# A change to a kernel

A Trainium2 kernel in raw Bass. Each change is traced through the code before it is run; then its result is given, and at the end why.

## The inputs

From the reference program:

~~~python
D_MODEL = 2048
BATCH = 1
SEQ = 256
DEPTH = 1
MIX_WIDTH = D_MODEL
MLA_WIDTH = D_MODEL // 2
HGRN_WIDTH = MIX_WIDTH - MLA_WIDTH
MLA_HEADS = 8
MLA_V_DIM = MLA_WIDTH // MLA_HEADS
MLA_NOPE_DIM = 128
MLA_ROPE_DIM = 64
MLA_Q_RANK = D_MODEL // 4
MLA_KV_RANK = D_MODEL // 8
ROPE_BASE = 10000.0
Q_BLOCK = 128
HGRN_HEADS = 8
HGRN_KEY_DIM = 128
HGRN_VAL_DIM = HGRN_WIDTH // HGRN_HEADS
HGRN_QK_WIDTH = HGRN_HEADS * HGRN_KEY_DIM
HGRN_CHUNK = 64
D_FF = 4 * D_MODEL
NORM_EPS = 1e-6
N_MOD = 6
IN_WIDTH = MLA_Q_RANK + MLA_KV_RANK + MLA_ROPE_DIM + 3 * HGRN_QK_WIDTH + 2 * HGRN_WIDTH
GRID_W = 64
WIN_R = 8
WIN_C = 16
ATTN_HEADS = 8
HEAD_DIM = 128
D_ATTN = ATTN_HEADS * HEAD_DIM
D_CONV = D_MODEL // 2
CONV_WIDTH = 31
CONV_PAD = CONV_WIDTH // 2
D_FF_2 = -(-8 * D_MODEL // (3 * 256)) * 256
EPS = 1e-6
IN_SPLITS = [D_ATTN, D_ATTN, D_ATTN, D_CONV, D_CONV, D_MODEL, D_MODEL]
N_IN = sum(IN_SPLITS)
_drawn_inputs = setup_inputs
def setup_inputs(seed=0):
    out = dict(first_inputs(seed))
    for name, value in second_inputs(seed + 1).items():
        if name != "x":
            out[name + "_2"] = value
    return out
def setup_inputs(seed=0):
    import zlib
    import numpy as np
    out = dict(_drawn_inputs(seed))
    spreads = {}
    factors = {'post_mix_g': 2.77,
     'pre_mlp_g': 2.831,
     'post_mlp_g': 2.819,
     'q_norm_g': 8.0,
     'kv_norm_g': 5.683,
     'hgrn_norm_g': 12.739,
     'hgrn_lb_logits_fwd': 3.093,
     'hgrn_lb_logits_bwd': 3.414,
     'rpb_2': 2.677,
     'conv_ln_b_2': 3.74,
     'b_dw_2': 2.782}
    for name, (base, spread) in spreads.items():
        noise = np.random.default_rng([zlib.crc32(name.encode()), seed]).standard_normal(out[name].shape)
        drawn = base * np.exp(spread * noise) if base else spread * noise
        out[name] = __import__('jax').numpy.asarray(drawn.astype(out[name].dtype))
    for name, factor in factors.items():
        out[name] = (out[name] * factor).astype(out[name].dtype)
    return out
~~~

## The kernel

This version passes the check below. Parts that the changes do not touch are left out, as marked.

~~~python
from contextlib import ExitStack
import numpy as np
import concourse.bass as bass
from concourse import mybir
F32 = mybir.dt.float32
F32R = mybir.dt.float32r
I32 = mybir.dt.int32
U8 = mybir.dt.uint8
ALU = mybir.AluOpType
ACT = mybir.ActivationFunctionType
AX = mybir.AxisListType
P = 128
T = 256
D = 2048
DT = D // P
# ... lines 16 to 19 left out
NW = 512
# ... lines 21 to 34 left out
GRID_W, WIN_C, WIN_R, GRID_ROWS = 64, 16, 8, 4
RPB_H, RPB_W = 2 * WIN_R - 1, 2 * WIN_C - 1
TAPS = 31
PAD = TAPS // 2
# ... lines 39 to 78 left out
        later, earlier = blocks[:, 1].ravel()[None], blocks[:, 0].ravel()[None]
# ... lines 80 to 132 left out
def build(nc, d, out):
    ctx = ExitStack()
    with ctx:
        at = [-(-nc.sbuf_base // 32) * 32]
        SBUF_END = nc.sbuf_usable_end
        def place(name, shape, dt, offset=None):
            size = int(np.prod(shape[1:])) * {F32: 4, F32R: 4, I32: 4, U8: 1}[dt]
            size = -(-size // 32) * 32
            if offset is None:
# ... lines 142 to 145 left out
        def sem(name):
            return ctx.enter_context(nc.semaphore(name))
# ... lines 148 to 155 left out
        acts = place("acts", [P, DT, 2, T], F32R)
# ... lines 157 to 167 left out
        ring = place("ring", [P, 4, T], F32)
# ... lines 169 to 172 left out
        square = ring[:, 0:2, :].rearrange("p k t -> p (k t)")
# ... lines 174 to 183 left out
        ps = ctx.enter_context(nc.psum_tensor("ps", [P, 8, 512], F32))
# ... lines 185 to 218 left out
        kr = ring[:, 2, :]
# ... lines 220 to 231 left out
        bias = place("bias", [P, 2, HEADS, GRID_ROWS, GRID_W], F32, big + 72 * size_tile)
# ... lines 233 to 250 left out
        in_q = lin(w_in, acts, width=NW, step=NW, kind="tokens_raw", out=q_tok)
        in_kv = lin(w_in, acts, col0=Q_RANK, width=KV_RANK + ROPE, step=NW, kind="tokens_raw", out=kv_tok)
        l_q, l_f, l_b, l_g = (lin(w_in, acts, col0=832 + 1024 * i, out=o)
                              for i, o in ((0, hq), (1, hf), (2, hb), (4, hg)))
        l_v = lin(w_in, acts, col0=832 + 3 * 1024, width=NW, step=NW, kind="tokens_raw",
# ... lines 256 to 261 left out
        w_or = lin(d["w_out"][0], acts[:, HEADS:], row_tile=HEADS, row_tiles=HEADS, width=NW, step=NW,
                   kind="tokens_add")
        up = [lin(d["w_up"][0], acts, col0=h * D_FF // 2, out=ff1, kind="relu2", tmp=tmp1 if h else tmp_up)
# ... lines 265 to 267 left out
        in_2 = lin(d["w_in_2"][0], acts, out=pr2)
        in_v = lin(d["w_in_2"][0], acts, col0=2 * HEADS * P, width=NW, step=NW, kind="tokens_raw",
                   out=v2_tok[:].rearrange("p s h d -> p s (h d)"))
        att_o = lin(d["w_attn_o_2"][0], heads_2, row_tiles=8, out=gate2[:, 0:16, :], kind="gated", tmp=tmp2)
        conv_o = lin(d["w_conv_o_2"][0], acts[:, 8:16], row_tiles=8, out=gate2[:, 0:16, :],
                     kind="gated_add", tmp=tmp2)
        out_2 = lin(d["w_out_2"][0], acts, width=NW, step=NW, kind="tokens")
        gate_l = lin(d["w_gate_up_2"][0], acts, out=None, kind="gate", tmp=tmp3)
        up_l = lin(d["w_gate_up_2"][0], acts, col0=ug, out=ff2, kind="up", tmp=tmp3)
# ... lines 277 to 282 left out
            Phase("ukv", 1, [(ukv, i, 0) for i in range(HEADS)]),
            Phase("in_f", 1, [(x, i, 0) for x in (l_f, l_b, l_q) for i in range(4)],
                  sides(gate_a[15:32] + shift_m, sorted([*range(4), *range(9, 48), 33, 35, 36, 40, 41, 43]))),
            Phase("in_hg", 1, [(l_g, i, 0) for i in range(4)], sides(scale_m[0:6], range(1, 7))),
            Phase("w_oa", 1, [(w_oa, i, 0) for i in range(4)], sides(scale_m[6:22], sorted([*range(4, 16), 5, 6, 8, 9]))),
            Phase("w_or", 1, [(w_or, i, 0) for i in range(4)], sides(scale_m[22:32], range(10))),
            Phase("up_0", 8, [(up[0], 0, 2), (up[0], 1, 2)], sides([(5, r, i) for r in range(2) for i in range(2)], (1, 3, 5, 7))),
            Phase("down_0", 1, [(down[0], i, 0) for i in range(4)]),
            Phase("up_1", 8, [(up[1], 0, 2), (up[1], 1, 2)]),
            Phase("down_1", 1, [(down[1], i, 0) for i in range(4)]),
            Phase("in_c", 4, [(in_2, 12, 2), (in_2, 13, 2)]),
            Phase("in_qk", 4, [(in_2, 0, 2), (in_2, 1, 2)]),
            Phase("in_v2", 1, [(in_v, i, 0) for i in range(2)]),
            Phase("in_g", 1, [(in_2, 20 + i, 0) for i in range(16)]),
            Phase("att_o", 1, [(att_o, i, 0) for i in range(panels)]),
            Phase("conv_o", 1, [(conv_o, i, 0) for i in range(panels)]),
            Phase("out_2", 1, [(out_2, i, 0) for i in range(4)]),
            Phase("gate_up", D_FF2 // CW, [(gate_l, 0, 1), (up_l, 0, 1)]),
            Phase("down_2", 1, [(down2, i, 0) for i in range(D // NW)]),
        ], uses=[0] * SLOTS)
        plan_sides(phases)
        by_name = {ph.name: ph for ph in phases}
        landed = [sem(f"landed{s}") for s in range(SLOTS)]
        first_landed = [sem(f"first_landed{s}") for s in range(SLOTS)]
        hi_ready = sem("hi_ready")
        lo_ready = sem("lo_ready")
        chunk_used = sem("chunk_used")
        half_ready = sem("half_ready")
        summed = sem("summed")
        scale_used, shift_used, gains_ready = sem("scale_used"), sem("shift_used"), sem("gains_ready")
        row_out = sem("row_out")
        mod_landed = [sem(f"mod_landed{s}") for s in range(MOD_SLOTS)]
# ... lines 315 to 320 stand in the diff
        def chunk_seq(ph, it, j):
            return ph.chunk0 + it * ph.n_chunks + j
        def freed(ph, it, j, first):
            if j >= SLOTS:
                return chunk_seq(ph, it, j - SLOTS) + 1
            if first:
                before = ph.last_before[j % SLOTS]
                return None if before is None else before + 1
            return chunk_seq(ph, it - 1, max(i for i in range(ph.n_chunks) if i % SLOTS == j % SLOTS)) + 1
        IDLE_BANK = 2 * ((by_name["w_or"].panel0 + 2) % 2)
        def panel_seq(ph, it, b):
            return ph.panel0 + it * ph.n_panels + b
        def piece_seq(ph, it, n):
            return ph.piece0 + it * len(ph.side) + n
        def pieces_at(ph, j):
            return [(n, *piece) for n, (at_chunk, *piece) in enumerate(ph.side) if at_chunk == j]
        def side_all(name):
            ph = by_name[name]
            return ph.piece0 + len(ph.side) * ph.iters
        def opening_slot(n, section):
            slot = 2 * (n % 2) + 1 - section
            return (mod_more, slot, more_landed[slot]) if n % 4 >= 2 else (mod_w, slot, mod_landed[slot])
        def half_seq(ph, it, b):
            return ph.half0 + it * ph.n_panels + b
        def extra_seq(ph, it, b):
            return ph.extra0 + it * ph.n_extra + sum(EXTRA[x.kind] for x, _, _ in ph.body[:b])
        def token_bank(ph, b):
            if ph.name == "in_s":
                return 2 * b
            return 6 if ph.name == "in_v" else 2 * bank_pair(ph, b)
        def bank_pair(ph, b):
            return (ph.panel0 + b) % 2
# ... lines 353 to 376 left out
        class Split:
            def __init__(self, src, tiles, dst):
                self.src, self.tiles, self.dst = src, tiles, dst
                self.hi = count("split_hi", tiles // 2)
                self.lo = count("split_lo", tiles // 2)
        class Attention:
            def __init__(self, v, v_tok, prob, prob_t, dst, scale, bias=None, lag=1):
# ... lines 384 to 386 left out
                self.scale, self.bias = scale, bias
# ... lines 388 to 390 left out
                self.biased = count("att_biased", UNITS if bias is not None else 0)
# ... lines 392 to 395 left out
                self.turned = count("att_turned", UNITS)
                self.moved = count("att_moved", UNITS)
                self.out = count("att_out", HEADS)
                self.hi = count("att_hi", HEADS)
                self.lo = count("att_lo", HEADS)
        class Tokens:
            def __init__(self, y, row, gain=None, partial=False, row_landed=None, stream=True):
                self.y, self.row, self.gain, self.partial, self.stream = y, row, gain, partial, stream
                self.row_mm = count("row_mm", 1 if row_landed is None else 0)
                self.row_moved = count("row_moved", 4 if row_landed is None else 0)
                self.row_ready = self.row_moved(4) if row_landed is None else (row_landed, 16)
# ... lines 407 to 414 left out
        class Turn:
            def __init__(self, xh, gain, shift=None, parked=None, halves=2):
                self.xh, self.gain, self.shift, self.parked = xh, gain, shift, parked
# ... lines 418 to 420 left out
                self.turned = count("xh_turned", DT)
                self.ring = count("h_ring", DT if shift else 0)
                self.hi = count("h_high", DT)
                self.lo = count("h_low", DT)
# ... lines 425 to 431 left out
        att2 = Attention(None, v2_tok, prob2, prob2_t, heads_2, NA_SCALE, bias, lag=2)
        s_conv = Split(zc, HEADS, acts[:, HEADS:2 * HEADS])
        s_merged = Split(gate2, DT, acts)
# ... lines 435 to 440 left out
        def weighed(o, half, b):
            cut = slice(b * NW, (b + 1) * NW)
            if o is o_1:
# ... lines 444 to 479 left out
        bias_rows = bias[:].rearrange("p s h i c -> p (s h i c)").rearrange("p (n w) -> p n w", w=512)
        block = ctx.enter_context(nc.Block())
        @block.sync
        def _(sp):
            sp.dma_start(consts[:, :], d["consts"]).then_inc(loads, 16)
            for dst, src in vector_loads(d, v_rows, early=True):
                sp.dma_start(dst, src).then_inc(loads, 16)
# ... lines 487 to 501 left out
            def chunk(ph, it, j, first):
# ... lines 503 to 505 left out
                if free is not None:
# ... lines 507 to 509 left out
                src = lin_.w[row:row + kn * P, bass.ds(panel * lin_.step + lin_.col0, lin_.width)]
                slot = j % SLOTS
                to = wide[0][:, slot, 0:kn, 0:lin_.width] if lin_.by_token else w_raw[:, slot, 0:kn, 0:lin_.width]
                sp.dma_start(to, src.rearrange("(k p) n -> p k n", p=P)).then_inc(landed[slot], 16)
            def side(ph, it, n, section, r, i):
# ... lines 515 to 517 left out
                elif n == 0:
# ... lines 519 to 534 left out
                        load_x()
                if ph.iters > 1:
                    with sp.Fori(1, ph.iters) as it:
                        for j in range(ph.n_chunks):
                            chunk(ph, it, j, False)
                            for piece in pieces_at(ph, j):
                                side(ph, it, *piece)
            for g in range(8):
                half, quarter = divmod(g, 4)
                cut = slice(quarter * NW, (quarter + 1) * NW)
                sp.wait_ge(*o_4.added(g + 1))
                sp.dma_start(out[0, half * P:(half + 1) * P, cut], y_4[:, half, cut]).then_inc(out_stored, 16)
            sp.wait_ge(out_stored, 8 * 16)
        @block.gpsimd
        def _(pool):
            pool.dma_start(masks_i[:, :], d["masks"]).then_inc(late_loads, 16)
            for dst, src in vector_loads(d, v_rows, early=False):
                pool.dma_start(dst, src).then_inc(late_loads, 16)
            pool.dma_start(pos_i[ROPE:P, :],
                           d["positions"][0:1, :].to_broadcast([ROPE, T])).then_inc(pos_landed, 16)
            ph = phases[0]
            for j in range(ph.n_chunks):
                b, k0, kn = ph.chunks[j]
                lin_, p0, _ = ph.body[b]
                if j == 0:
                    pool.wait_ge(shift_used, FIRST_CHUNK)
                if j >= SLOTS:
                    pool.wait_ge(lo_ready, j - SLOTS + 1)
                pool.dma_start(wide[0][:, j % SLOTS, 0:kn, 0:lin_.width],
                               lin_.w[k0 * P:(k0 + kn) * P,
                                      p0 * lin_.step + lin_.col0:p0 * lin_.step + lin_.col0 + lin_.width]
                               .rearrange("(k p) n -> p k n", p=P)).then_inc(first_landed[j % SLOTS], 16)
# ... lines 567 to 573 stand in the diff
                pool.tensor_scalar(ring[:, k % 4, :], acts[:, k, 0, :].bitcast(F32), tile[:, c0 + k:c0 + k + 1], None,
                                   ALU.subtract).then_inc(t_2.ring.sem, 1)
            pool.wait_ge(summed, summed_all("down_1"))
            pool.wait_ge(*t_3.turned(DT))
            for r in range(GRID_ROWS):
                for i in range(GRID_ROWS):
                    src = bass.AP(d["rpb_2"].tensor,
                                  (i - r + WIN_R - 1) * RPB_W + WIN_C - 1 - (GRID_W - 1),
                                  [[1, GRID_W], [RPB_H * RPB_W, HEADS], [1, GRID_W]])
                    rows = slice((r % 2) * GRID_W, (r % 2 + 1) * GRID_W)
                    pair = r * GRID_ROWS + i
                    pool.wait_ge(chunk_used, chunk_seq(by_name["in_c"], pair // 4, 2 * (pair % 4)) + 1)
                    pool.dma_start(bias[rows, r // 2, :, i, :], src).then_inc(bias_landed, 16)
            pool.wait_ge(ln_norm, 2 * HEADS)
            pool.dma_start(row_3[:, :], d["mix_post_g_2"][0:1, :].to_broadcast([P, D])).then_inc(row_3_landed, 16)
            pool.wait_ge(extra, extra_all("gate_up"))
            pool.dma_start(row_4[:, :], d["ffn_post_g_2"][0:1, :].to_broadcast([P, D])).then_inc(row_4_landed, 16)
        @block.tensor
        def _(pe):
            def panel(ph, it, b, first):
                lin_ = ph.body[b][0]
                seq, pair = panel_seq(ph, it, b), bank_pair(ph, b)
                if not (first and ph.panel0 + b < 2):
                    pe.wait_ge(summed, seq - 1)
                ids = chunk_ids(ph, b)
                for j in ids:
                    _, k0, kn = ph.chunks[j]
                    slot = j % SLOTS
                    pe.wait_ge(lo_ready, chunk_seq(ph, it, j) + 1)
                    if first and b == 0 and ph.name in ready and ph.name not in turns:
                        pe.wait_ge(*ready[ph.name](k0 + kn))
                    for k in range(kn):
# ... lines 606 to 622 left out
            def token_chunk(ph, j, halves=(0, 1)):
# ... lines 624 to 628 left out
                for k in range(kn):
                    at_first, at_last = j == ids[0] and k == 0, j == ids[-1] and k == kn - 1
                    hi, lo = (wide[i][:, slot, k, 0:lin_.width] for i in (1, 2))
                    for half in halves:
                        o = ps[:, bank + half, 0:lin_.width]
                        a_hi, a_lo = (lin_.act[:, k0 + k, i, half * P:(half + 1) * P] for i in range(2))
                        pe.matmul(o, a_hi, hi, start=at_first, stop=False, skip_group_check=True)
                        pe.matmul(o, a_hi, lo, start=False, stop=False, skip_group_check=True)
                        mm = pe.matmul(o, a_lo, hi, start=False, stop=at_last, skip_group_check=True)
                if halves[-1] == 1:
                    mm.then_inc(chunk_used, 1)
                elif j == ids[-1]:
# ... lines 641 to 660 left out
            def turn(t, tiles):
                for k in tiles:
                    if k >= 8 and k % 2 == 0:
                        pe.wait_ge(*t.lo(k - 6))
# ... lines 665 to 668 left out
                    mm.then_inc(t.turned.sem, 1)
# ... lines 670 to 673 left out
            def spread_row(o):
                for k in range(DT):
                    mm = pe.matmul(ps[:, 4 + k // 4, (k % 4) * P:(k % 4 + 1) * P],
                                   o.gain[:, k:k + 1].to_broadcast([P, P]), ident, start=True, stop=True)
# ... lines 678 to 680 left out
            ready = {
                "uq": lambda k: (lat_lo, 6), "up_0": t_2.lo, "in_c": t_3.lo, "gate_up": t_4.lo,
                "w_oa": att1.lo, "w_or": lambda k: (h_lo, -(-k // 4)), "att_o": att2.lo,
                "conv_o": lambda k: s_conv.lo(k // 2), "out_2": lambda k: s_merged.lo(k // 2),
# ... lines 685 to 693 left out
            def attention_step(a, scores, u):
                def pv(h):
                    pe.wait_ge(*a.moved(2 * h + 2))
                    if h >= 1:
                        pe.wait_ge(*a.lo(h))
# ... lines 699 to 707 left out
                if 0 <= v < UNITS:
# ... lines 709 to 714 left out
                    mm.then_inc(a.turned.sem, 1)
# ... lines 716 to 725 left out
            def beside(ph, j, first):
# ... lines 727 to 729 left out
                if ph.name == "in_f":
# ... lines 731 to 740 left out
                    if j in (31, 32):
                        pe.wait_ge(*att1.lo(HEADS))
# ... lines 743 to 767 left out
                if ph.name == "att_o" and 1 <= j <= 4:
                    for k in (2 * j - 2, 2 * j - 1):
                        pe.wait_ge(ln_sq, k + 1)
                        pe.matmul(ps[:, 5, 0:T], ones[:, :], ring[:, k % 4, :], start=k == 0,
# ... lines 772 to 783 left out
            def keep_warm(bank, n):
                for _ in range(n):
                    pe.matmul(ps[:, bank, 128:384], ident, consts[:, C_IDENT:C_IDENT + 2 * P], start=True, stop=True,
                              skip_group_check=True)
# ... lines 788 to 813 left out
            def turn_x(half):
                for quarter in range(4):
# ... lines 816 to 822 left out
                    mm.then_inc(t_1.turned.sem, 2)
            def opening_chunk(block, c):
                ph, j = phases[0], 6 * block + c
                pe.wait_ge(*t_1.lo(ph.chunks[j][1] + 2))
# ... lines 827 to 831 left out
            def start():
# ... lines 833 to 844 left out
                keep_warm(7, 4)
# ... lines 846 to 868 left out
            def turn_latent():
                pe.wait_ge(summed, 3)
                pe.wait_ge(lat_scaled, 4)
                for k in range(7):
                    for half in range(2):
                        src = q_tok[:, half, k * P:(k + 1) * P] if k < 4 else \
                            kv_tok[:, half, (0, P, P + ROPE)[k - 4]:(P, 2 * P, 2 * P + ROPE)[k - 4]]
                        mm = pe.transpose(ps[:, k % 4, k // 4 * T + half * P:k // 4 * T + (half + 1) * P], src, ident)
# ... lines 877 to 935 left out
                    for h in range(HEADS):
                        s, t = (0, P) if way == 0 else (P, 0)
                        pe.matmul(ps[:, 4 + 2 * way + h // 4, (h % 4) * P:(h % 4 + 1) * P],
                                  kk[:, h, s:s + P], qq[:, h, t:t + P], start=True, stop=True).then_inc(off_mm, 1)
            def outputs():
                pe.wait_ge(off_moved, 4)
                for h in range(HEADS):
                    for t in range(2):
                        o = ps[:, 4 + h // 2, (h % 2) * T + t * P:(h % 2) * T + (t + 1) * P]
                        pe.matmul(o, hv_tok[:, t, h, :], a_diag[:, h, t, :], start=True, stop=False)
                        mm = pe.matmul(o, hv_tok[:, 1 - t, h, :], a_off[:, 1 - t, h, :], start=False, stop=True)
                    mm.then_inc(ho_mm, 1)
            def sum_heads():
                for h in range(HEADS):
                    pe.wait_ge(ho_sq, h // 2 + 1)
                    if h == 0:
                        pe.wait_ge(ho_moved, 1)
                    sel = consts[:, C_HEAD + HEADS - h:C_HEAD + 2 * HEADS - h]
                    mm = pe.matmul(ps[0:HEADS, 4, 0:T], sel, kf[:, h, :], start=h == 0, stop=h == HEADS - 1)
                mm.then_inc(ho_sum, 1)
            def spread_heads():
                pe.wait_ge(*ho_stat(3))
                pe.wait_ge(ho_moved, 4)
                for h in range(HEADS):
                    mm = pe.matmul(ps[:, 4 + h // 2, (h % 2) * T:(h % 2 + 1) * T],
                                   consts[0:HEADS, C_IDENT + h:C_IDENT + h + 1].to_broadcast([HEADS, P]),
                                   rstd_h, start=True, stop=True)
                    if h % 4 == 3:
                        mm.then_inc(ho_sum, 1)
            def before_up_0():
                pe.wait_ge(side_products, side_all("w_or"))
# ... lines 967 to 973 stand in the diff
                pe.wait_ge(summed, summed_all("down_1") - 1)
                keep_warm(2 * ((by_name["down_1"].panel0 + 2) % 2), 2)
                turn_first(t_3)
                keep_warm(2 * ((by_name["down_1"].panel0 + 2) % 2), 8)
                turn(t_3, range(8))
            def before_in_v2():
                pe.wait_ge(bias_landed, 16 * GRID_ROWS ** 2)
                for i in range(2):
                    bias_step(i)
            def before_in_g():
                pe.wait_ge(bias_done, 8)
                attention_step(att2, scores_2, 0)
            def before_att_o():
                pe.wait_ge(conv_step, TAPS * HEADS)
                pe.wait_ge(*att2.lo(HEADS))
                for k in range(HEADS):
                    mm = pe.matmul(ps[:, 4, 0:T], ones[:, :], zc[:, k, :], start=k == 0, stop=k == HEADS - 1)
                mm.then_inc(ln_mm, 1)
            def before_gate_up():
                pe.wait_ge(summed, summed_all("out_2") - 1)
                keep_warm(2 * ((by_name["out_2"].panel0 + 2) % 2), 2)
                turn_first(t_4)
                keep_warm(2 * ((by_name["out_2"].panel0 + 2) % 2), 8)
                turn(t_4, range(8))
            hooks = {
                "up_0": before_up_0, "in_c": before_in_c,
                "in_v2": before_in_v2, "in_g": before_in_g, "att_o": before_att_o,
                "gate_up": before_gate_up,
            }
            start()
            for ph in phases[1:]:
# ... lines 1005 to 1015 left out
        def _(act):
            def round_chunk(ph, it, j, first):
                b, _, kn = ph.chunks[j]
                lin_, slot = ph.body[b][0], j % SLOTS
                if ph is phases[0]:
# ... lines 1021 to 1025 left out
                if free is not None:
# ... lines 1027 to 1054 left out
            def token_squares(ph, b):
# ... lines 1056 to 1073 left out
                for half in range(2):
                    if b or half:
                        act.wait_ge(*o.squared(2 * b + half))
                    if kind == "tokens":
                        if half == 1:
                            act.wait_ge(*o.weighed(b + 1))
                        src = ps[:, 2 * bank_pair(ph, b) + half, :]
                    else:
                        src = o.y[:, half, b * NW:(b + 1) * NW]
                    if o is o_1 and b and half == 0:
                        act.wait_ge(*o.power(2 * b))
                    if o is o_2 and b >= 2 and half == 0:
# ... lines 1086 to 1088 left out
                    act.activation(square, src, ACT.Square,
# ... lines 1090 to 1092 left out
                if o is o_1:
                    weighed_square(o, b, 0, 2 * b + 2)
                    weighed_square(o, b, 1, 2 * b + 2)
                if o is o_2 and b:
                    weighed_square(o, b - 1, 0)
                    weighed_square(o, b - 1, 1)
            def weighed_square(o, b, half, after=None):
                last = b == D // NW - 1
                act.wait_ge(*o.squared(after if after is not None else 2 * b + 4 if o.partial else 2 * b + 3 + half))
# ... lines 1102 to 1107 left out
                act.activation(square, weighed(o, half, b), ACT.Square, scale=D ** -0.5,
# ... lines 1109 to 1119 left out
            def latent_scale():
                act.wait_ge(lat_stat, 4)
                for b, (tok, rank) in enumerate(((q_tok, Q_RANK), (kv_tok, KV_RANK))):
                    for half in range(2):
                        act.activation(tok[:, half, 0:rank], tok[:, half, 0:rank], ACT.Identity,
                                       scale=lat_root[:, b, half:half + 1]).then_inc(lat_scaled, 1)
            def latent_high():
                act.wait_ge(lat_turned, 1)
                for k in LATENT_ORDER:
                    src = ps[:, k % 4, k // 4 * T:(k // 4 + 1) * T]
                    if k == 6:
                        act.copy(kr[ROPE:P, :], src[ROPE:P]).then_inc(kr_moved, 1)
                    else:
                        act.activation(lat[:, k, 0, :], src, ACT.Identity, scale=latent_gain(k)).then_inc(lat_hi, 1)
# ... lines 1134 to 1141 left out
            def turn_norm(t):
# ... lines 1143 to 1149 left out
                for i, half, cut in sorted(pieces(), key=lambda p: p[1]):
                    act.activation(t.xh[:, half, cut], x_tok[:, half, cut], ACT.Identity,
                                   scale=x_root[:, half:half + 1]).then_inc(t.scaled.sem, 1)
            def square_last(o, ph, half):
                b = ph.n_panels - 1
                act.wait_ge(*o.squared(2 * b + half))
                if o.stream:
                    act.wait_ge(*o.power(7 if half else 6))
                if o.partial:
                    if half:
                        act.wait_ge(summed, panel_seq(ph, 0, b) + 1)
                    else:
                        act.wait_ge(*o.half_added(1))
                    src = o.y[:, half, b * NW:(b + 1) * NW]
                else:
                    if half:
                        act.wait_ge(chunk_used, chunk_seq(ph, 0, ph.n_chunks - 1) + 1)
                    else:
                        act.wait_ge(*o.first_half(1))
                    src = ps[:, 2 * bank_pair(ph, b) + half, :]
                act.activation(square, src, ACT.Square,
                               accum_out=y_sums[:, half, b:b + 1]).then_inc(o.squared.sem, 1)
            def scale_half(o, t, half, quarter):
                act.wait_ge(*t.stat(3 * half + 3))
                act.wait_ge(*added_at(o, half, quarter))
                cut = slice(quarter * NW, (quarter + 1) * NW)
                act.activation(t.xh[:, half, cut], x_tok[:, half, cut], ACT.Identity,
                               scale=x_root[:, half:half + 1]).then_inc(t.scaled.sem, 1)
            def turn_high(t, tiles):
                for k in tiles:
                    src = ps[:, 4 + k // 2 % 4, k % 2 * T:(k % 2 + 1) * T]
                    act.wait_ge(*t.turned((k | 1) + 1))
                    if t.shift is not None:
                        tile, c0 = t.shift
                        if k == 0:
                            act.wait_ge(mods_done, 10)
# ... lines 1186 to 1191 stand in the diff
            def root(ap, stat, half=0):
                act.wait_ge(*stat(3 * half + 1))
                act.activation(ap, ap, ACT.Sqrt).then_inc(stat.sem, 1)
            def split_tiles(s, first, end):
                for k in range(first, end, 2):
                    act.copy(s.dst[:, k:k + 2, 0, :], s.src[:, k:k + 2, :]).then_inc(s.hi.sem, 1)
            def move_values(tok, turned, moved):
                flat = tok.rearrange("p s h d -> p (s h d)")
                for i in range(4):
                    act.wait_ge(*turned(4 * i + 4))
                    act.copy(flat[:, i * 512:(i + 1) * 512], ps[:, 4 + i, :]).then_inc(moved.sem, 1)
            def attention_step(a, u):
                if u < UNITS:
                    act.wait_ge(*a.maxed(2 * u + 2))
                    if u >= 2:
                        act.wait_ge(*a.turned(u - 1))
                    src = ps[:, 4 + u % 2, 0:T] if a.bias is None else a.prob[:, u % 2, :]
                    act.activation(a.prob[:, u % 2, :], src, ACT.Exp, bias=small[:, u, 1:2],
                                   scale=a.scale if a.bias is None else 1.0,
                                   accum_out=small[:, u, 2:3]).then_inc(a.exped.sem, 1)
                if 2 <= u < UNITS + 2:
                    v = u - 2
                    h, half = divmod(v, 2)
                    act.wait_ge(*a.turned(v + 1))
                    if h >= 2:
                        act.wait_ge(*a.out(h - 1))
                    act.copy(a.prob_t[:, h % 2, :, half * P:(half + 1) * P],
                             ps[:, 6, 0:T].rearrange("p (s q) -> p s q", s=2)).then_inc(a.moved.sem, 1)
                if u >= 4 and u % 2 == 0 and (u - 4) // 2 < HEADS:
                    h = (u - 4) // 2
                    act.wait_ge(*a.out(h + 1))
                    act.copy(a.dst[:, h, 0, :], ps[:, 7, 0:T]).then_inc(a.hi.sem, 1)
            def beside(ph, it, j, first):
# ... lines 1225 to 1250 left out
                if ph.name == "att_o":
                    if 2 <= j <= 5:
                        for k in (2 * j - 4, 2 * j - 3):
# ... lines 1254 to 1256 left out
                            act.activation(ring[:, k % 4, :], zc[:, k, :], ACT.Square).then_inc(ln_sq, 1)
# ... lines 1258 to 1261 left out
                    if j in (12, 13):
                        for k in range(4 * j - 48, 4 * j - 44):
                            act.wait_ge(ln_norm, k + 1)
                            act.activation(cb[:, k, :], zc[:, k, :], ACT.Sigmoid,
                                           bias=column("conv_ln_b_2", k)).then_inc(ln_sig, 1)
# ... lines 1267 to 1280 left out
            def start():
# ... lines 1282 to 1287 left out
                for half in range(2):
                    for quarter in range(4):
                        act.wait_ge(*t_1.turned(8 * half + 2 * quarter + 2))
# ... lines 1291 to 1293 left out
                for block in range(1, BLOCKS + 1):
# ... lines 1295 to 1301 left out
                    for k in range(4 * block - 4, 4 * block):
                        act.activation(acts[:, k, 0, :], x_turned[:, k, :], ACT.Identity, scale=gains[:, k:k + 1],
                                       bias=mods[:, k:k + 1]).then_inc(t_1.hi.sem, 1)
# ... lines 1305 to 1312 left out
            def forget_step(j):
# ... lines 1314 to 1322 left out
                if j in (34, 35, 38, 39):
# ... lines 1324 to 1327 left out
                    for h in range(4 * quad, 4 * quad + 4):
                        act.activation(f[:, h, :], f[:, h, :], ACT.Identity, scale=lb[:, 2 * i + 1, h:h + 1],
                                       bias=lb[:, 2 * i, h:h + 1]).then_inc(f_done, 1)
            def hgrn_step(g):
# ... lines 1332 to 1354 left out
                if g == 29:
                    for i in range(2):
                        heads = slice(4 * i, 4 * i + 4)
                        act.wait_ge(h_out, 2 * i + 2)
                        act.copy(acts[:, HEADS + 4 * i:HEADS + 4 * i + 4, 0, :], qb[:, heads, :]).then_inc(h_hi, 1)
# ... lines 1360 to 1405 left out
        def _(dve):
            count = [0]
            def link(ins):
                ins.then_inc(dve_chain, 1)
                count[0] += 1
                dve.wait_ge(dve_chain, count[0])
            def remainder(ph, it, j):
# ... lines 1413 to 1417 left out
                dve.tensor_tensor(low[cut], raw[cut], high[cut].bitcast(F32), ALU.subtract).then_inc(lo_ready, 1)
# ... lines 1419 to 1465 left out
            def modulation(ph, it, first, n, section, r, i):
# ... lines 1467 to 1471 left out
                if first and r == 0:
                    ins = dve.tensor_scalar(acc, mod_w[:, slot, :], c, None, ALU.mult)
                else:
                    dve.wait_ge(side_products, piece_seq(ph, it, n) - 1)
                    ins = dve.scalar_tensor_tensor(acc, mod_w[:, slot, :], c, acc, ALU.mult, ALU.add)
                ins.then_inc(side_products, 1)
            def convolution(tile, n, done):
                tap = (PAD, *range(PAD), *range(PAD + 1, TAPS))[n]
                shift = tap - PAD
                to, end = max(0, -shift), min(T, T - shift)
                w = cols[:, bass.ds(tile + (COLUMN["w_dw_2"] + tap * HEADS), 1)]
                z_ = z[:, bass.ds(tile, 1), to + shift:end + shift]
                o = zc[:, bass.ds(tile, 1), to:end]
                if n == 0:
                    ins = dve.tensor_scalar(o, z_, w, cols[:, bass.ds(tile + COLUMN["b_dw_2"], 1)],
                                            ALU.mult, ALU.add)
                else:
                    dve.wait_ge(conv_step, done)
                    ins = dve.scalar_tensor_tensor(o, z_, w, o, ALU.mult, ALU.add)
                ins.then_inc(conv_step, 1)
            def evict(ph, it, b, first):
# ... lines 1493 to 1512 left out
                elif lin_.kind == "gated":
                    o = lin_.out[:, tiles, :]
                    dve.tensor_tensor(o, o, tmp, ALU.mult).then_inc(extra, 1)
                elif lin_.kind == "gated_add":
# ... lines 1517 to 1520 left out
                elif lin_.kind == "gate":
                    dve.wait_ge(sigmoid_ready, it + 1)
                    dve.tensor_tensor(gate3[:, :, :], gate3[:, :, :], tmp, ALU.mult).then_inc(extra, 1)
                else:
# ... lines 1525 to 1530 left out
                    hi = lin_.out[:, tiles, 0, :]
                    dve.tensor_scalar(hi, tmp, 1.0, None, ALU.mult).then_inc(extra, 1)
                    dve.wait_ge(extra, ex + 2)
                    dve.tensor_tensor(lin_.out[:, tiles, 1, :], tmp, hi.bitcast(F32), ALU.subtract).then_inc(extra, 1)
            def token_evict(ph, b):
# ... lines 1536 to 1543 left out
                if kind == "tokens_add":
                    dve.tensor_tensor(o.y[:, :, cut], o.y[:, :, cut], ps[:, bank:bank + 2, :],
                                      ALU.add).then_inc(summed, 1)
                    if o is o_1:
                        weighing(o, b)
                    elif b:
# ... lines 1550 to 1565 left out
            def weigh(o, b):
# ... lines 1567 to 1569 left out
                if o is o_1:
# ... lines 1571 to 1578 left out
            def cross(o, b, half):
                last = b == D // NW - 1
                if o is o_1 and b == 0 and half == 0:
# ... lines 1582 to 1615 left out
            def add_last(o, ph, half):
                b = ph.n_panels - 1
                if o.partial:
# ... lines 1619 to 1623 left out
                    ins = dve.tensor_tensor(y, y, ps[:, 2 * bank_pair(ph, b) + half, :], ALU.add)
                    ins.then_inc(*((summed, 1) if half else (o.half_added.sem, 1)))
            def weigh_last(o, ph, half):
                b = ph.n_panels - 1
                y, row = o.y[:, half, b * NW:(b + 1) * NW], o.row[:, b * NW:(b + 1) * NW]
                if o.partial:
                    if half:
                        dve.wait_ge(summed, panel_seq(ph, 0, b) + 1)
                    else:
                        dve.wait_ge(*o.half_added(1))
                    dve.tensor_tensor(weighed(o, half, b), y, row, ALU.mult).then_inc(o.weighed.sem, 1)
                else:
                    ins = dve.tensor_tensor(y, ps[:, 2 * bank_pair(ph, b) + half, :], row, ALU.mult)
                    ins.then_inc(*((summed, 1) if half else (o.weighed.sem, 1)))
            def residual(o, ph, to, half, quarters=range(4)):
                if o.partial or not half:
                    dve.wait_ge(*o.weighed(4 + half))
                else:
                    dve.wait_ge(summed, summed_all(ph.name))
                for quarter in quarters:
                    cut = slice(quarter * NW, (quarter + 1) * NW)
                    y = weighed(o, half, quarter) if o.stream else o.y[:, half, cut]
                    dve.scalar_tensor_tensor(to[:, half, cut], y, y_root[:, half:half + 1],
                                             x_tok[:, half, cut], ALU.mult, ALU.add).then_inc(o.added.sem, 1)
            def turn_low(o, t, before, ph):
                for k in range(DT + 2):
                    if k in (2, 6):
                        residual(o, before, x_tok, 0, [2 + k // 4])
                        residual(o, before, x_tok, 1, [2 + k // 4])
                    if k in (6, 10, 14):
                        remainder(ph, 0, k // 4)
# ... lines 1655 to 1668 stand in the diff
                add_last(o, before, 0)
                if o.partial:
                    weigh_last(o, before, 0)
                dve.wait_ge(*o.squared(7))
                half_root(y_sums, y_root, o.stat, 0)
                if not o.partial:
                    weigh_last(o, before, 0)
                cross(o, 3, 0)
                half_inverse(y_root, o.stat, 0)
                stream_root(o, t, 0)
                residual(o, before, x_tok, 0, [0])
                half_inverse(x_root, t.stat, 0)
                add_last(o, before, 1)
                if o.partial:
                    weigh_last(o, before, 1)
                dve.wait_ge(*o.squared(8))
                half_root(y_sums, y_root, o.stat, 1)
                if not o.partial:
                    weigh_last(o, before, 1)
                cross(o, 3, 1)
                half_inverse(y_root, o.stat, 1)
                stream_root(o, t, 1)
                residual(o, before, x_tok, 1, [0])
                half_inverse(x_root, t.stat, 1)
                residual(o, before, x_tok, 0, [1])
                residual(o, before, x_tok, 1, [1])
                if ph.name == "up_0":
                    take_mods(2, 8, IDLE_BANK)
                    scale_gain("pre_mlp_g", 4)
                remainder(ph, 0, 0)
                turn_low(o, t, before, ph)
            def finish(o, ph):
# ... lines 1701 to 1718 left out
            def latent_low():
                dve.wait_ge(kr_moved, 1)
                for k, rounded in LATENT_ROUNDED.items():
                    dve.wait_ge(lat_hi, rounded)
                    dve.scalar_tensor_tensor(lat[:, k, 1, :], ps[:, k % 4, k // 4 * T:(k // 4 + 1) * T], latent_gain(k),
                                             lat[:, k, 0, :].bitcast(F32), ALU.mult,
                                             ALU.subtract).then_inc(lat_lo, 1)
            def scale_gain(name, scale):
                dve.scalar_tensor_tensor(gains[:, :], mods[:, scale * DT:(scale + 1) * DT], 1.0,
# ... lines 1728 to 1732 left out
            def split_tiles(s, first, end):
                for k in range(first, end, 2):
                    dve.wait_ge(*s.hi(k // 2 + 1))
                    dve.tensor_tensor(s.dst[:, k:k + 2, 1, :], s.src[:, k:k + 2, :],
                                      s.dst[:, k:k + 2, 0, :].bitcast(F32), ALU.subtract).then_inc(s.lo.sem, 1)
            def attention_step(a, u):
                if u < UNITS:
                    dve.wait_ge(*a.scores(u + 1))
                    src = ps[:, 4 + u % 2, 0:T]
                    if a.bias is not None:
                        if u >= 2:
                            dve.wait_ge(*a.turned(u - 1))
                        h, half = divmod(u, 2)
                        dve.scalar_tensor_tensor(
                            a.prob[:, u % 2, :], src, a.scale,
                            a.bias[:, half, h, :, :].rearrange("p i c -> p (i c)"),
                            ALU.mult, ALU.add).then_inc(a.biased.sem, 1)
                        dve.wait_ge(*a.biased(u + 1))
                        src = a.prob[:, u % 2, :]
                    dve.tensor_reduce(small[:, u, 0:1], src, AX.X, ALU.max).then_inc(a.maxed.sem, 1)
                    dve.wait_ge(*a.maxed(2 * u + 1))
                    dve.tensor_scalar(small[:, u, 1:2], small[:, u, 0:1],
                                      -(a.scale if a.bias is None else 1.0), None,
# ... lines 1756 to 1763 left out
                if u >= 4 and u % 2 == 0 and (u - 4) // 2 < HEADS:
                    h = (u - 4) // 2
                    dve.wait_ge(*a.hi(h + 1))
                    dve.tensor_tensor(a.dst[:, h, 1, :], ps[:, 7, 0:T], a.dst[:, h, 0, :].bitcast(F32),
                                      ALU.subtract).then_inc(a.lo.sem, 1)
# ... lines 1769 to 1775 left out
            def layer_norm_step(j):
# ... lines 1777 to 1781 left out
                if 1 <= j <= 4:
                    for k in (2 * j - 2, 2 * j - 1):
                        dve.tensor_tensor(zc[:, k, :], zc[:, k, :], mean[:, :], ALU.subtract).then_inc(ln_center, 1)
# ... lines 1785 to 1837 left out
            def shift_piece(block, p):
# ... lines 1839 to 1844 left out
                for k in range(2):
                    w, c = tile[:, slot, k * NW:(k + 1) * NW], silu_c[:, DT + 2 * p + k:DT + 2 * p + k + 1]
                    if p == 0 and k == 0:
                        ins = dve.tensor_scalar(acc, w, c, None, ALU.mult)
                    else:
                        dve.wait_ge(shift_used, 2 * n + k)
                        ins = dve.scalar_tensor_tensor(acc, w, c, acc, ALU.mult, ALU.add)
                    ins.then_inc(shift_used, 1)
# ... lines 1853 to 1863 left out
            def apply_block(block):
# ... lines 1865 to 1867 left out
                else:
                    dve.wait_ge(*t_1.lo(4 * block))
                for k in tiles:
                    dve.tensor_scalar(ring[:, k % 4, :], x_turned[:, k, :], gains[:, k:k + 1], mods[:, k:k + 1],
                                      ALU.mult, ALU.add).then_inc(t_1.ring.sem, 1)
                for k in tiles:
                    dve.wait_ge(*t_1.ring(k + 1))
                    dve.wait_ge(*t_1.hi(k + 1))
                    dve.tensor_tensor(acts[:, k, 1, :], ring[:, k % 4, :], acts[:, k, 0, :].bitcast(F32),
                                      ALU.subtract).then_inc(t_1.lo.sem, 1)
            def forget_step(j):
                if j == 29:
                    for i, name in enumerate(("hgrn_lb_logits_fwd", "hgrn_lb_logits_bwd")):
                        dve.tensor_tensor(lb[:, 2 * i, :], column(name, 0, HEADS), column(name, HEADS, HEADS),
                                          ALU.subtract).then_inc(lb_diff, 1)
# ... lines 1883 to 1897 left out
            def hgrn_step(g):
# ... lines 1899 to 1927 left out
                if g in (30, 31):
# ... lines 1929 to 1931 left out
                    dve.tensor_tensor(acts[:, tiles, 1, :], qb[:, 4 * i:4 * i + 4, :],
                                      acts[:, tiles, 0, :].bitcast(F32), ALU.subtract).then_inc(h_lo, 1)
# ... lines 1934 to 1981 left out
            def rope(i):
                r = slice(ROPE, P)
                n = 1 if i == 0 else 2
                x = ring[r, 2:3, :] if i == 0 else q1[r, 2 * i - 2:2 * i, 1, :]
# ... lines 1986 to 1988 left out
                turned = ps[r, 4 + i % 4, 0:n * T].rearrange("p (h t) -> p h t", t=T)
                sin, cos = (cos_sin[r, k:k + 1, :].to_broadcast([ROPE, n, T]) for k in (1, 0))
                dve.tensor_tensor(rot[r, 0:n, :], turned, sin, ALU.mult).then_inc(rot_done, 1)
# ... lines 1992 to 2020 left out
def follow_stream(eng, phases, split, evict, hooks, beside, opening=None, boundary=None, boundaries=()):
    def run(ph, it, first, before, after):
        for b in range(len(ph.body)):
            ids = chunk_ids(ph, b)
            turned = first and b == 0 and ph.name in boundaries
            if turned:
                boundary(ph, before[0])
            elif b or not before or before[0].name not in AHEAD:
# ... lines 2029 to 2033 left out
            elif ph.name in AHEAD:
                split(after, 0, 0, True, [0])
            if turned:
                pass
            elif b:
                evict(ph, it, b - 1, first)
            elif before:
                evict(*before)
            elif opening:
# ... lines 2043 to 2049 left out
    before = None
    for ph, after in zip(phases, [*phases[1:], None]):
# ... lines 2052 to 2056 left out
        before = (ph, ph.iters - 1, last, ph.iters == 1)
def chunk_ids(ph, b):
    return [j for j, (bb, _, _) in enumerate(ph.chunks) if bb == b]
def vector_loads(d, v_rows, early):
    for name, rows in VECTORS:
        src = d[name].rearrange("a (r p) -> (a r) p", p=P) if name != "w_dw_2" else \
            d[name][0].rearrange("j (r p) -> (j r) p", p=P)
        done = 0
        while done < rows:
            tile, at_row = divmod(COLUMN[name] + done, P)
            n = min(rows - done, P - at_row)
            if early == (tile == 0):
                yield v_rows[at_row:at_row + n, tile, :], src[done:done + n, :]
# ... lines 2070 to 2091 left out
~~~

## The check

Each version is built for the chip and then run in the instruction-level simulator with its race detector on. The run must end, and the outputs must be finite and agree with the reference within bounds. A version can fail by a data race, a semaphore race, a deadlock, NaN or inf, wrong values, a read of memory that it has not written, or a refusal by the build. The simulator fills memory that was never written with NaN and refuses most reads of bytes that still belong to an earlier tile. The race detector takes semaphore waits and drains, with what follows from them, as order. Queue order serves between TensorE's matmuls and transposes, except in the row-tile case below; on another engine it does not order a compute instruction's write after an earlier compute instruction's read, whatever the distance. It also counts as data races, when nothing orders them, two engines on one PSUM bank and 32-partition quadrant, reads included; two matmuls from different row tiles of one tiling mode into one bank and quadrant; and two Pool instructions in which different Q7 cores both read or both write the same 16 partitions, the cores being counted from each operand's start partition. A wait on an engine's compute instruction covers its earlier compute instructions. Most reads of SBUF or PSUM bytes last written under another tensor's name are refused, padding included.

## Change 1, to the kernel above

~~~diff
--- before.py
+++ after.py
@@ -315,6 +315,7 @@
         more_landed = [sem(f"more_landed{s}") for s in range(MOD_SLOTS)]
         side_products = sem("side_products")
         mod_mm = sem("mod_mm")
+        act_shifted, dve_shifted = sem("act_shifted"), sem("dve_shifted")
         mods_done = sem("mods_done")
         extra = sem("extra")
         sigmoid_ready = sem("sigmoid_ready")
@@ -567,7 +568,7 @@
             tile, c0 = t_2.shift
             pool.wait_ge(mods_done, 10)
             pool.wait_ge(*o_1.power(8))
-            for k in range(DT):
+            for k in range(0, DT, 2):
                 if k >= 4:
                     pool.wait_ge(*t_2.lo(k - 3))
                 pool.wait_ge(*t_2.hi(k + 1))
@@ -967,7 +968,7 @@
                 pe.wait_ge(summed, summed_all("w_or") - 1)
                 sum_mods(mod_acc, [0, 1], IDLE_BANK)
                 turn_first(t_2)
-                keep_warm(IDLE_BANK + 1, 6)
+                keep_warm(IDLE_BANK + 1, 2)
                 turn(t_2, range(8))
                 pe.wait_ge(mods_done, 10)
             def before_in_c():
@@ -1186,6 +1187,11 @@
                             act.wait_ge(gains_ready, BLOCKS + 1)
                         act.activation(acts[:, k, 0, :], src, ACT.Identity, scale=t.gain[:, k:k + 1],
                                        bias=tile[:, c0 + k:c0 + k + 1]).then_inc(t.hi.sem, 1)
+                        if k % 4 == 1:
+                            if k >= 4:
+                                act.wait_ge(*t.lo(k - 3))
+                            act.activation(ring[:, k % 4, :], src, ACT.Identity, scale=t.gain[:, k:k + 1],
+                                           bias=tile[:, c0 + k:c0 + k + 1]).then_inc(act_shifted, 1)
                     else:
                         act.activation(acts[:, k, 0, :], src, ACT.Identity,
                                        scale=t.gain[:, k:k + 1]).then_inc(t.hi.sem, 1)
@@ -1655,14 +1661,24 @@
                     if k >= 2:
                         n = k - 2
                         src = ps[:, 4 + n // 2 % 4, n % 2 * T:(n % 2 + 1) * T]
-                        if t.shift is not None:
-                            dve.wait_ge(*t.ring(n + 1))
-                            less = ring[:, n % 4, :]
+                        hi = acts[:, n, 0, :].bitcast(F32)
+                        if t.shift is not None and n % 4 == 3:
+                            tile, c0 = t.shift
+                            dve.wait_ge(*t.turned((n | 1) + 1))
+                            dve.tensor_scalar(ring[:, n % 4, :], src, t.gain[:, n:n + 1], tile[:, c0 + n:c0 + n + 1],
+                                              ALU.mult, ALU.add).then_inc(dve_shifted, 1)
+                            dve.wait_ge(dve_shifted, n // 4 + 1)
+                        elif t.shift is not None and n % 4 == 1:
+                            dve.wait_ge(act_shifted, n // 4 + 1)
+                        elif t.shift is not None:
+                            dve.wait_ge(*t.ring(n // 2 + 1))
                         dve.wait_ge(*t.hi((n | 1) + 1))
-                        if t.shift is None:
-                            less = acts[:, n, 0, :].bitcast(F32)
-                        ins = dve.scalar_tensor_tensor(acts[:, n, 1, :], src, t.gain[:, n:n + 1], less,
-                                                       ALU.mult, ALU.subtract)
+                        if t.shift is not None and n % 2:
+                            ins = dve.tensor_tensor(acts[:, n, 1, :], ring[:, n % 4, :], hi, ALU.subtract)
+                        else:
+                            less = hi if t.shift is None else ring[:, n % 4, :]
+                            ins = dve.scalar_tensor_tensor(acts[:, n, 1, :], src, t.gain[:, n:n + 1], less,
+                                                           ALU.mult, ALU.subtract)
                         ins.then_inc(t.lo.sem, 1)
                 dve.wait_ge(*t.lo(DT))
             def boundary(o, t, before, ph):
~~~

### Trace

1. The hunks, in order:
 - Two new semaphores, `act_shifted` and `dve_shifted`.
 - The Pool loop over `ring[:, k % 4, :]` for `t_2` runs over k = 0, 2, ..., 14, with 8 increments of `t_2.ring` where there were 16.
 - `keep_warm(IDLE_BANK + 1, ...)` goes from 6 matmuls to 2.
 - `turn_high`, in the shift branch, gains for k = 1, 5, 9, 13 a second ACT activation from PSUM `src` into ring slot 1, incrementing `act_shifted`.
 - `turn_low` on DVE: n = 3, 7, 11, 15 write ring slot 3 themselves; n % 4 == 1 waits for `act_shifted`; even n waits for `t.ring(n // 2 + 1)`; odd n subtracts `hi` from the ring slot.

2. Arithmetic. Even n: Pool writes hi - shift, and DVE forms src * gain - (hi - shift), the residual of the shifted value. Odd n: the ring holds src * gain + shift, and DVE subtracts `hi`. Both give the same quantity. `t.gain[:, n:n + 1]` and `tile[:, c0 + n:...]` are the scale and bias that the high part uses. The values agree.

3. Ring counts. Do the 8 increments match the waits? Pool at k = 0, 2, 4, 14 brings the count to 1, 2, 3, 8. DVE at n = 0, 2, 4, 14 waits for 1, 2, 3, 8. They match. `t_1.ring` belongs to the opening, and `turn_low` waits on the ring only where `t.shift` is set. Whether another user of `h_ring` has a base after `t_2` lies in omitted lines; none is printed.

4. Pool reuse. At k = 4 it waits `t_2.lo(1)`, whose instruction (n = 0) read slot 0. At k = 14 it waits `lo(11)`, which covers n = 10 on slot 2. Closed by `pool.wait_ge(*t_2.lo(k - 3))`.

5. ACT's first write to slot 1. `square` covers slots 0 and 1, and Pool used to wait for `o_1.power(8)`. Does ACT at k = 1 have that order? It waited for `t.stat(6)` in `scale_half` for half 1, if the omitted boundary calls it as DVE's printed sequence suggests; `half_inverse(x_root, t.stat, 1)` comes after `cross(o, 3, 1)` on DVE. Also, `gains_ready` at `BLOCKS + 1` is waited for at k = 0, and `scale_gain("pre_mlp_g", 4)` follows the cross on DVE. Assuming that helper's omitted tail raises `gains_ready`, and that `stream_root(o, t, 1)`, called before it and omitted too, waits for `power(8)`, that line closes it. Later trips: k = 5 waits `lo(2)`, k = 13 waits `lo(10)`, each covering the previous slot 1 reader.

6. Could the new ACT waits deadlock? ACT at k = 5 needs `lo(2)`. DVE n = 0 needs hi(2) and ring(1); n = 1 needs act_shifted 1 and hi(2). All of these precede k = 5 on ACT. At k = 13, lo(10) needs hi(10) and act_shifted 3, both issued by k = 9. No cycle appears.

7. PSUM sharing between ACT and DVE. `src` for tiles 0 and 1 is `ps[:, 4 + k // 2 % 4, ...]`: bank 4 for both, in different halves of its columns, on all 128 partitions. ACT's order is hi tile 0 (hi = 1), hi tile 1 (hi = 2), then the new activation reading bank 4 columns 256 to 511, incrementing `act_shifted` to 1. DVE at n = 0 waits for `t.ring(1)` and then `t.hi((0 | 1) + 1)`, that is hi(2). It then reads bank 4 columns 0 to 255 in `scalar_tensor_tensor`. Does anything make it also await the new activation?

8. Ring(1) comes from Pool k = 0, which waited for hi(1), `mods_done` and `power(8)`. Hi(2) is raised by the activation before the new one. A wait covers earlier instructions of ACT, never the one after. `dve.wait_ge(act_shifted, n // 4 + 1)` stands only in the n % 4 == 1 branch, first reached at n = 1. The new ACT read of bank 4 and the DVE read at n = 0 are therefore unordered. In the old code hi((n | 1) + 1) = 2 was exactly what kept ACT out of the bank, since tile 1's high part was its last ACT reader there.

9. Are two reads a conflict? The Trainium skill's page "PSUM — Partial Sum Buffer" says that any two different engines on one bank and 32-partition quadrant at once collide, ScalarE and VectorE reads included, even at disjoint columns. The check counts the same. The pair is a race in all four quadrants.

10. Middle and last trips. n = 4: ACT k = 5 reads bank 6 after hi(6), and DVE n = 4 waits hi(6) and ring(3). Pool k = 4 waited only for hi(5). Unordered again. n = 12: ACT k = 13 reads bank 6 after hi(14), and DVE n = 12 waits hi(14). Same.

11. Does n % 4 == 3 have the same trouble? DVE n = 3 reads bank 5 after waiting only for turned(4), but n = 2 already waited for hi(4) and ACT makes no extra read for tiles 2 and 3. That closes on the n = 2 wait.

12. DVE's own slot 3. Is the write at n = 11 after the read at n = 7 (lo count 8)? The waits before it include ring(6), whose Pool k = 10 waited `lo(7)`; act_shifted 3 and hi(12), through lo(6); and turned(12), whose printed PE wait is lo(4). None reaches lo(8), and DVE queue order does not serve a write after a read. By contrast `apply_block` has `dve.wait_ge(*t_1.lo(4 * block))` for its own ring. At n = 7 the needed lo(4) could come through ACT scaling quarter 3, whose place is omitted. At n = 11 and 15 the printed lines show no path. This is a second probable race.

13. `keep_warm` with 2 matmuls removes no wait and writes only idle results. The read after write inside n % 4 == 3 is closed by `dve.wait_ge(dve_shifted, n // 4 + 1)`: values 1, 2, 3, 4 for n = 3, 7, 11, 15. The new operands are fp32 or fp32r in SBUF or PSUM with per-partition scalars, like those beside them; Pool touches no PSUM.

14. Weighing. The values and counts hold and no cycle is seen. The bank 4 pair of step 8 depends on no omitted line and comes first, at n = 0 of the `up_0` boundary; the slot 3 reuse follows it. The forecast is a data race reported as a PSUM bank conflict between ACT's added activation and DVE's low part.

Verdict before the run: it fails with a data race (chance of passing: 4 in 100).

### Result

The version failed with a data race.

~~~text
PsumBankConflict: PSUM bank conflict (core 0): DVE READ(ps) and the earlier Activation READ(ps) both use PSUM bank 4, partitions 0-31, and nothing orders them: the earlier instruction is Activation instruction #369 and engine DVE is only synchronized with Activation instructions through #368.
Prior Instruction I-13195 : ACT Activation out=[dt.float32@ring_63_set+256:[[1024, 128], [1, 256]]] in=[dt.float32@ps_set+2304:[[4096, 128], [1, 256]], dt.float32@mods_60_set+49:[[96, 128], [1, 1]], dt.float32@gains_61_set+1:[[16, 128], [1, 1]], 0] func=ActivationFunctionType.Identity  update:S[act_shifted]++1
Current Instruction I-16805 : DVE TensorScalarPtr wait:S[h_high]>=18 out=[dt.float32r@acts_53_set+256:[[8192, 128], [1, 256]]] in=[dt.float32@ps_set+2048:[[4096, 128], [1, 256]], dt.float32@gains_61_set:[[16, 128], [1, 1]], dt.float32@ring_63_set:[[1024, 128], [1, 256]]] op0=AluOpType.mult reverse0=False op1=AluOpType.subtract reverse1=False apply_transpose=False is_tensor_scalar_addr=False is_scalar_tensor_tensor=True is_tensor_tensor_scan=False negate_second_output=False  update:S[h_low]++1
~~~

## Trying a fix

Steps 7, 8 and 10 found this: Activation #369 is the `act_shifted` copy at k = 1, while DVE's n = 0 read holds only #368, through `h_high` at 18. DVE must await `act_shifted` at n = 0, 4, 8, 12. Step 12's slot 3 reuse needs `t.lo(n - 3)`.

~~~diff
--- before.py
+++ after.py
@@ -1665,4 +1665,6 @@
                         if t.shift is not None and n % 4 == 3:
                             tile, c0 = t.shift
+                            if n >= 4:
+                                dve.wait_ge(*t.lo(n - 3))
                             dve.wait_ge(*t.turned((n | 1) + 1))
                             dve.tensor_scalar(ring[:, n % 4, :], src, t.gain[:, n:n + 1], tile[:, c0 + n:c0 + n + 1],
@@ -1673,4 +1675,6 @@
                         elif t.shift is not None:
                             dve.wait_ge(*t.ring(n // 2 + 1))
+                            if n % 4 == 0:
+                                dve.wait_ge(act_shifted, n // 4 + 1)
                         dve.wait_ge(*t.hi((n | 1) + 1))
                         if t.shift is not None and n % 2:
~~~

At n = 0, 4, 8, 12 DVE enters the bank after ACT's last read there, and n = 7, 11, 15 write slot 3 after lo(4), lo(8), lo(12). ACT's k = 5, 9, 13 need lo(2), lo(6), lo(10), all earlier than the DVE waits on them, so those waits make no cycle. The risk is the left-out ACT boundary order, where a late `round_chunk` could meet the added waits, or an unseen user of the ring. A pass is likely. Chance of passing: 85 in 100.

The patched version passed the check.

The run confirms that the patched version passes, without timing it or running it on a chip; no run tested either hunk alone, so the slot 3 wait is not proven necessary. The patch cures the fault: DVE's even read in banks 4 and 6 now follows ACT's added read, giving up that overlap. The wait at `n % 4 == 1` repeats the value awaited at the tile before. The forecast's remark on `round_chunk` rested on left-out lines.

## Why change 1 failed

The deciding rule is that no two engines may be in one PSUM bank and 32-partition quadrant without order, reads included. It comes from the check and from the Trainium skill's page "PSUM — Partial Sum Buffer", which adds that colliding reads mostly return wrong data. Before the change, hi(2) marked ACT's last read of the tile pair's bank. A chip would be harmed when the reads overlap.

The trace in hindsight. Steps 7 and 8 decided it, and both hold. The message confirms the first pair; the later pairs of step 10 recount correctly, but no message reports them.

The reuse in step 12 also recounts. Before n = 11 the printed waits reach at most lo(7), and lo(8) is needed; before n = 15 they reach at most lo(11), and lo(12) is needed. The patched version closes this with `dve.wait_ge(*t.lo(n - 3))`. No run reported it, so it stays likely.

Step 5 rested on the omitted boundary calls, the body of `stream_root` and the tail of `scale_gain`; step 12 left n = 7 open on omitted lines.

To carry over. When a second PSUM read is added after an engine's existing completion increment, check that every other engine's access to that bank in the same 32-partition quadrants, including the neighbouring tile's, is ordered before or after the new read, for example by a wait on the new read's semaphore. When a ring slot moves to a new writer on another engine, recheck its wait for the slot's previous reader.
